# A change to a kernel

A Trainium2 kernel in raw Bass. Each change is traced through the code before it is run; then its result is given, and at the end why.

## The inputs

From the reference program:

~~~python
D_MODEL = 1024
BATCH = 1
SEQ = 256
DEPTH = 1
RET_WIDTH = D_MODEL
RET_HEADS = 8
RET_HEAD_DIM = RET_WIDTH // RET_HEADS
RET_CHUNK = 128
ROPE_BASE = 10000.0
LRU_WIDTH = D_MODEL
LRU_BLOCKS = 8
LRU_BLOCK_DIM = LRU_WIDTH // LRU_BLOCKS
LRU_C = 8.0
CONV_WIDTH = 4
MIX_WIDTH = RET_WIDTH + LRU_WIDTH
IN_SPLITS = (RET_WIDTH, 2 * RET_WIDTH, 3 * RET_WIDTH, 4 * RET_WIDTH, 4 * RET_WIDTH + LRU_WIDTH)
IN_WIDTH = 4 * RET_WIDTH + 2 * LRU_WIDTH
NORM_EPS = 1e-6
D_MIX = D_MODEL
HEAD_DIM = 64
ATTN_WIDTH = D_MIX // 2
CONV_WIDTH_2 = D_MIX // 4
POOL_WIDTH = D_MIX - ATTN_WIDTH - CONV_WIDTH_2
N_ATTN_HEADS = ATTN_WIDTH // HEAD_DIM
POOL_WINDOWS = (2, 4, 8, 16)
N_POOL_GROUPS = len(POOL_WINDOWS)
POOL_GROUP = POOL_WIDTH // N_POOL_GROUPS
CONV_K = 3
MOBA_BLOCK = 256
MOBA_TOP_K = 3
NUM_BUCKETS = 32
MAX_DISTANCE = 1024
D_FF = ((8 * D_MODEL // 3 + 255) // 256) * 256
IN_COLS = 3 * ATTN_WIDTH + 3 * CONV_WIDTH_2 + POOL_WIDTH
DEEPNORM_ALPHA = (2.0 * DEPTH) ** 0.25
def setup_inputs(seed=0):
    out = dict(first_inputs(seed))
    for name, value in second_inputs(seed + 1).items():
        if name != "x":
            out[name + "_2"] = value
    for name, value in third_inputs(seed + 2).items():
        if name != "x":
            out[name + "_3"] = value
    return out
def setup_inputs(seed=0):
    import zlib
    import numpy as np
    out = dict(_drawn_inputs(seed))
    spreads = {}
    factors = {'conv_b': 3.721,
     'gate_a_b': 8.0,
     'gate_x_b': 8.0,
     'mem_norm_3': 8.0,
     'ffn1_norm_3': 5.315,
     'xattn_norm_3': 8.0,
     'ffn2_norm_3': 5.523,
     'rwkv_w1_3': 8.0,
     'rwkv_w2_3': 8.0,
     'rwkv_a0_3': 6.872,
     'rwkv_k_k_3': 8.0,
     'rwkv_k_a_3': 5.341,
     'rwkv_ln_w_3': 6.423,
     'rwkv_ln_b_3': 8.0,
     'gmlp_v_norm_3': 33.467,
     'gmlp_b_s_3': 5.336}
    for name, (base, spread) in spreads.items():
        noise = np.random.default_rng([zlib.crc32(name.encode()), seed]).standard_normal(out[name].shape)
        drawn = base * np.exp(spread * noise) if base else spread * noise
        out[name] = __import__('jax').numpy.asarray(drawn.astype(out[name].dtype))
    for name, factor in factors.items():
        out[name] = (out[name] * factor).astype(out[name].dtype)
    return out
~~~

## The kernel

This version passes the check below. Parts that the changes do not touch are left out, as marked.

~~~python
import math
from contextlib import ExitStack
import numpy as np
import concourse.bass as bass
from concourse import mybir
F32 = mybir.dt.float32
ALU = mybir.AluOpType
ACT = mybir.ActivationFunctionType
AX = mybir.AxisListType
P = 128
T = 256
C = 1024
# ... lines 13 to 30 left out
    unit, bank, out = 0, 0, {}
    for name, np_, nd in stages:
        out[name] = (unit, bank)
        unit, bank = unit + np_ + nd, bank + np_
# ... lines 35 to 51 left out
def constants():
# ... lines 53 to 60 left out
    out["mean_h"] = (half / 64.0).astype(f)
    out["centre_h"] = (np.eye(P, dtype=f) - out["mean_h"]).astype(f)
# ... lines 63 to 128 left out
class Ctx:
    def __init__(self, nc, ctx, io):
        self.nc, self.io = nc, io
        self.S = Sems(nc, ctx)
# ... lines 133 to 141 left out
        self.eps = sb("eps", [P, 4])
# ... lines 143 to 157 left out
        self.ps = ctx.enter_context(nc.psum_tensor("ps", [P, 8, 512], F32))
    def p(self, name, j=0, n=1):
        return self.par[:, PCOL[name] + j:PCOL[name] + j + n]
    def c(self, name):
        a, b = CCOL[name]
        return self.con[:, a:b]
# ... lines 164 to 231 left out
def d_unit(c, pe, n, x2, first, last, j=None, before={}):
    c.wait_loaded(pe, n, j)
    w = c.ring[:, n % UNITS, :].rearrange("p (k n) -> p k n", k=2)
    for m in range(KB):
        if m in before:
            before[m]()
        for k in range(2):
            mm = c.nc.tensor.matmul(c.ps[:, 4 + m // 2, (m % 2) * T:(m % 2) * T + T],
                                    w[:, k, m * P:m * P + P], x2(k),
                                    start=first and k == 0 and m % 2 == 0, stop=last and k == 1,
# ... lines 242 to 255 left out
def try_root(c, act, n):
    c.nc.scalar.activation(c.std[:, 0:1], c.eps[:, 0:1], ACT.Sqrt).then_inc(c.S["std_tried"], 1)
# ... lines 258 to 271 left out
def rms_root(c, act, k):
    act.wait_ge(c.S["mean_sq_ready"], k + 1)
    c.nc.scalar.activation(c.std[:, 0:T], c.ps[:, 4, 0:T], ACT.Sqrt, bias=c.eps[:, 0:1])\
        .then_inc(c.S["std_ready"], 1)
def lone_root(c, act, k):
    act.wait_ge(c.S["mean_sq_ready"], k + 1)
    c.nc.scalar.activation(c.small[:, 232:234], c.ps[:, 4, 0:2], ACT.Sqrt, bias=c.eps[:, 0:1])\
# ... lines 279 to 285 left out
    mm = c.nc.tensor.matmul
# ... lines 287 to 294 left out
        ins = mm(c.ps[:, 4, T + n * P:T + n * P + P], c.small[:, 234 + n:235 + n].to_broadcast([P, P]), c.c("ident"),
                 start=True, stop=True)
# ... lines 297 to 300 left out
        mm = c.nc.tensor.matmul(c.ps[:, 4, 0:T], c.c("mean_c"), c.sq[:, b, :], start=b == 0, stop=b == 1)
# ... lines 302 to 409 left out
def prepare_weights(c, pool, name, part=slice(None)):
    S, v = c.S, c.nc.gpsimd
    i = FAST_ORDER.index(name)
    end = FAST_Z[FAST_ORDER[i + 1]] if i + 1 < len(FAST_ORDER) else len(FAST_UNIT)
    for z in range(FAST_Z[name], end)[part]:
# ... lines 415 to 433 left out
def fast_products(c, pe, n, z, pairs, xs, ts, g, first, last, before_t=None, token_major=False,
                  before_last=None, between=None):
    mm = c.nc.tensor.matmul
# ... lines 437 to 443 left out
    for b, group in enumerate((("p1", "p2", "p6", "p3"), ("p5", "p7", "p4"))):
        if b and between:
            between()
        for i, p in enumerate(group):
            if p == "p6" and before_t:
                before_t()
            for j, k in enumerate(pairs):
# ... lines 451 to 453 left out
                ins = mm(fast_bank(c, g, b)[:, i * P:i * P + P], *(sides[::-1] if token_major else sides),
                         start=first and i == 0 and j == 0, stop=last and j == len(pairs) - 1,
# ... lines 456 to 463 left out
    S = c.S
# ... lines 465 to 506 left out
def copy_first(c, act, g):
    act.wait_ge(c.S["fast_bank0"], g + 1)
    c.nc.scalar.activation(first_product(c, g), fast_bank(c, g, 0)[:, 0:P], ACT.Copy).then_inc(c.S["fast_p1"], 1)
def fast_scalar(c, act, name, f):
    S, nc = c.S, c.nc
    _, q0 = PLAN[name]
    g = FAST_G[name]
    def first(g):
        copy_first(c, act, g)
    for i in range(FFI):
        if i == 0:
            c.wait_read(act, q0)
        else:
            first(g)
# ... lines 521 to 525 left out
        if i:
            first(g + 1)
# ... lines 528 to 531 left out
    for b in range(4):
        first(g + b)
# ... lines 534 to 539 left out
    v, S = c.nc.vector, c.S
# ... lines 541 to 565 left out
    S, v = c.S, c.nc.vector
# ... lines 567 to 596 left out
    S, r = c.S, RESID.index(name)
# ... lines 598 to 625 left out
NK = {name: i for i, name in enumerate(NORMS)}
# ... lines 627 to 635 left out
HR = {name: 4 * i + 4 for i, name in enumerate(RESID)}
DPROJ = ["b1_out", "b2_out", "b2_ffn"] + [n for n in RESID[1:] if n not in ("gm_out", "l0_xo", "l1_xo")]
def b1_scalar(c, act):
    S, nc, W = c.S, c.nc, c.work
# ... lines 640 to 647 left out
    def lru_gates(n):
# ... lines 649 to 652 left out
        bank = c.ps[:, 6 + n % 2, :]
        nc.scalar.activation(tmp[:, 0, :], bank[:, 0:T], ACT.Tanh, scale=0.5,
                             bias=c.small[:, 64 + n:65 + n]).then_inc(S["b1_gate_r"], 1)
        nc.scalar.activation(tmp[:, 1, :], bank[:, T:2 * T], ACT.Tanh, scale=0.5,
                             bias=c.small[:, 72 + n:73 + n]).then_inc(S["b1_gate_i"], 1)
        act.wait_ge(S["b1_gate_r"], n + 1)
        for s, (col, f) in enumerate(((80, ACT.Exp), (88, ACT.Tanh), (80, ACT.Tanh), (96, ACT.Exp))):
            nc.scalar.activation(tmp[:, 2 + s, :], tmp[:, 0, :], f, scale=c.small[:, col + n:col + n + 1],
                                 bias=c.small[:, col + n:col + n + 1]).then_inc(S["b1_gate_ready"], 1)
    n0, q0 = PLAN["b1_q"]
    for u in range(8):
# ... lines 664 to 666 left out
        else:
            copy_first(c, act, u - 2)
# ... lines 669 to 679 left out
    for u in range(4):
        copy_first(c, act, 6 + u)
# ... lines 682 to 698 left out
    nc.scalar.activation(W[7][:, :, :], W[7][:, :, :], ACT.Sqrt).then_inc(S["b1_lru_act"], 1)
    for p in range(5):
        gate(2 * p if p < 4 else 7)
        if p > 0:
            act.wait_ge(S["b1_var"], p)
            nc.scalar.activation(W[9][:, 2 * p - 2:2 * p, :],
                                 c.ps[:, 7, :].rearrange("p (m t) -> p m t", m=2), ACT.Sqrt,
                                 bias=c.eps[:, 0:1]).then_inc(S["b1_var_read"], 1)
# ... lines 707 to 716 left out
    S, nc, W = c.S, c.nc, c.work
# ... lines 718 to 816 left out
def b1_vector(c, dve, ch):
    S, nc, W = c.S, c.nc, c.work
    v = nc.vector
    for i, e in enumerate((EPS, 1e-5, 64e-5)):
        ch.step(v.memset(c.eps[:, i:i + 1], e))
# ... lines 822 to 976 left out
            lru_out(1)
    lru_out(2)
    lru_out(3)
    add_residual(c, dve, "b1_out", PLAN["b1_out"][0] + 7, 1.0)
    rms_vector(c, dve, "b1_out", c.h)
ALPHA = 2.0 ** 0.25
def at(v, step, j):
    return v if j is None else j * step + v
def ln_tensor(c, pe, k):
    S, mm = c.S, c.nc.tensor.matmul
    def mean():
        pe.wait_ge(S["ln_sum"], 6 * k + 3)
        for b in range(2):
            ins = mm(c.ps[:, 4, 0:T], c.c("mean_c"), c.sq[:, b, :], start=b == 0, stop=b == 1)
        ins.then_inc(S["ln_mean"], 1)
    def variance():
        pe.wait_ge(S["ln_sum"], 6 * k + 6)
        for b in range(2):
            ins = mm(c.ps[:, 5, 0:T], c.c("mean_c"), c.sq[:, b, :], start=b == 0, stop=b == 1)
        ins.then_inc(S["ln_var"], 1)
    mem_unit(c, pe, 4 * k, between=mean)
    mem_unit(c, pe, 4 * k + 1, between=variance)
    mem_unit(c, pe, 4 * k + 2)
    mem_unit(c, pe, 4 * k + 3)
LN_SQUARES = (None, 6, 7, 5)
def ln_square(c, b):
    if b == 0:
        return c.sq[:, 0:2, :]
    return c.ps[:, LN_SQUARES[b], :].rearrange("p (m t) -> p m t", m=2)
def ln_rstd(c):
    return c.ps[:, 4, T:2 * T]
def ln_scalar(c, act, k):
    S = c.S
    A = c.nc.scalar.activation
    g = FAST_G[("mem_k", "mem_v")[k]]
    for b in range(4):
        act.wait_ge(S["ln_centred"], 8 * k + 2 * b + 2)
        A(ln_square(c, b), c.h[:, 2 * b:2 * b + 2, :], ACT.Square).then_inc(S["ln_sq"], 1)
    copy_first(c, act, g)
    act.wait_ge(S["ln_var"], k + 1)
    A(c.std[:, 0:T], c.ps[:, 5, 0:T], ACT.Sqrt, bias=c.eps[:, 1:2]).then_inc(S["ln_std"], 1)
    def kept(u):
        if k == 0:
            return
        act.wait_ge(S["fast_read"], g + u + 1)
        A(token_view(c.work[9])[:, :, u * 256:u * 256 + 256].rearrange("p t (i n) -> p i t n", i=2),
          c.hid[:, u % 2, :].rearrange("p (i t n) -> p i t n", i=2, t=2), ACT.Copy).then_inc(S["mem_v_kept"], 1)
    def shifted(b):
        act.wait_ge(S["ln_scaled"], 8 * k + b + 1)
# ... lines 1026 to 1034 stand in the diff
            gains(c, NK["l0_ffn1"], b // 2)
    kept(1)
    for u in (2, 3):
        copy_first(c, act, g + u)
        kept(u)
def ln_vector(c, dve, k, n, gain, ch):
    S, v = c.S, c.nc.vector
    for b in range(4):
        if k == 0:
            wait_bank(c, dve, "b2_out", n, b)
            new = c.ps[:, 4 + b, :]
        else:
            g, new = FAST_G["b2_ffn"] + 2 * FFI + b, c.t1[:, b % 2, :]
            fast_sum(c, dve, g, new, lambda: wait_bank(c, dve, "b2_ffn", n, b), ch)
            dve.wait_ge(S["fast_read"], g + 1)
        v.scalar_tensor_tensor(
            out=c.h[:, 2 * b:2 * b + 2, :], in0=c.h[:, 2 * b:2 * b + 2, :], scalar=ALPHA,
            in1=new.rearrange("p (m t) -> p m t", m=2), op0=ALU.mult, op1=ALU.add)\
            .then_inc(S["ln_x"], 1)
        if b:
            dve.wait_ge(S["ln_x"], 4 * k + b + 1)
            if b > 1:
                dve.wait_ge(S["ln_sum"], 6 * k + b - 1)
            v.tensor_tensor(c.sq[:, 0:2, :], c.h[:, 0:2, :] if b == 1 else c.sq[:, 0:2, :],
                            c.h[:, 2 * b:2 * b + 2, :], ALU.add).then_inc(S["ln_sum"], 1)
    dve.wait_ge(S["ln_mean"], k + 1)
    for b in range(KB):
        v.tensor_tensor(c.h[:, b, :], c.h[:, b, :], c.ps[:, 4, 0:T], ALU.subtract)\
            .then_inc(S["ln_centred"], 1)
    for b in range(1, 4):
        dve.wait_ge(S["ln_sq"], 4 * k + b + 1)
        if b > 1:
            dve.wait_ge(S["ln_sum"], 6 * k + 3 + b - 1)
        v.tensor_tensor(c.sq[:, 0:2, :], c.sq[:, 0:2, :], ln_square(c, b), ALU.add).then_inc(S["ln_sum"], 1)
    name = ("mem_k", "mem_v")[k]
    g0, n0 = FAST_G[name], PLAN[name][0]
    def summed(u):
        out = c.hid[:, u % 2, :] if k else c.work[8][:, 2 * u:2 * u + 2, :].rearrange("p j t -> p (j t)")
        if k and u >= 2:
            dve.wait_ge(S["mem_v_kept"], u - 1)
        fast_sum(c, dve, g0 + u, out, lambda: c.wait_done(dve, n0 + u), ch)
    def scaled(b):
        v.scalar_tensor_tensor(out=c.h[:, b, :], in0=c.h[:, b, :], scalar=c.p(gain, b), in1=ln_rstd(c),
                               op0=ALU.mult, op1=ALU.mult).then_inc(S["ln_scaled"], 1)
    def folded_in(b):
        add_squares(c, dve, NK["l0_ffn1"], b)
    summed(0)
    dve.wait_ge(S["ln_std"], k + 1)
    ch.step(v.reciprocal(ln_rstd(c), c.std[:, 0:T]))
# ... lines 1084 to 1100 left out
    W = c.work
# ... lines 1102 to 1116 left out
    S, nc, V, mm = c.S, c.nc, b2_views(c), c.nc.tensor.matmul
# ... lines 1118 to 1187 left out
        ins = mm(c.ps[:, 5, b * T:b * T + T], c.wpool[:, b, :], V.pooled[:, b, :], start=True, stop=True)
# ... lines 1189 to 1203 left out
    name, S = "mem_k" if u < 4 else "mem_v", c.S
# ... lines 1205 to 1218 left out
def b2_scalar(c, act):
    S, nc, V = c.S, c.nc, b2_views(c)
# ... lines 1221 to 1235 left out
    for s in range(11):
        if s < 8:
            act.wait_ge(S["b2_max"], s + 1)
            lg = V.logit[s % 4]
            nc.scalar.activation(lg[:, 0:P], lg[:, 0:P], ACT.Exp, bias=c.small[:, 2 * s:2 * s + 1],
                                 accum_out=c.small[:, 32 + 2 * s:33 + 2 * s]).then_inc(S["b2_exp"], 1)
            nc.scalar.activation(lg[:, P:384], lg[:, P:384], ACT.Exp, bias=c.small[:, 2 * s + 1:2 * s + 2],
# ... lines 1243 to 1262 left out
def b2_vector(c, dve, ch):
    S, nc, V = c.S, c.nc, b2_views(c)
# ... lines 1265 to 1273 left out
    bias = c.table
# ... lines 1275 to 1302 left out
    for s in range(9):
# ... lines 1304 to 1313 left out
        if s < 8:
# ... lines 1315 to 1318 left out
            v.scalar_tensor_tensor(out=lg, in0=c.ps[:, 4 + s % 2, 0:384], scalar=0.125, in1=bias[:, s, :],
# ... lines 1320 to 1337 left out
        ins = v.tensor_scalar(V.mix[:, 6 + b, :], c.ps[:, 5, b * T:b * T + T], c.p("pool_scale_2", b), None,
                              ALU.mult)
# ... lines 1340 to 1353 left out
def conv_scalar(c, act, V):
    S, nc = c.S, c.nc
    n0, q0 = PLAN["b2_ffn"]
    def tap0(i, g):
# ... lines 1358 to 1360 left out
        for m in range(2):
            nc.scalar.activation(V.cv[2 * g + i % 2][:, m, :], src[:, m * T:m * T + T], ACT.Identity,
                                 scale=conv_column(c, "ffn_conv_w_2", 2, i, g, m),
                                 bias=conv_column(c, "ffn_conv_b_2", 0, i, g, m)).then_inc(S["b2_tap0"], 1)
# ... lines 1365 to 1367 left out
    for i in range(FFI):
        copy_first(c, act, FAST_G["b2_ffn"] + 2 * i)
# ... lines 1370 to 1372 left out
        copy_first(c, act, FAST_G["b2_ffn"] + 2 * i + 1)
# ... lines 1374 to 1378 left out
    for b in range(4):
        copy_first(c, act, FAST_G["b2_ffn"] + 2 * FFI + b)
def conv_vector(c, dve, V, ch):
    S, v = c.S, c.nc.vector
# ... lines 1383 to 1445 left out
    S, nc, W, mm = c.S, c.nc, c.work, c.nc.tensor.matmul
# ... lines 1447 to 1513 left out
def xattn_scalar(c, act, i, r):
    S, nc, W = c.S, c.nc, c.work
# ... lines 1516 to 1521 left out
    copy_first(c, act, g0)
# ... lines 1523 to 1529 left out
    for s in range(7):
        if s == 3:
            probabilities_kept(1)
        if s < 4:
            act.wait_ge(S["x_max"], 4 * i + s + 1)
            for n in range(2):
                nc.scalar.activation(W[2][:, 2 * s + n, :], c.bank(q0 + s)[:, n * T:n * T + T], ACT.Exp,
                                     scale=1.0 / 16, bias=c.small[:, 4 * s + n:4 * s + n + 1],
                                     accum_out=c.small[:, 32 + 4 * s + n:33 + 4 * s + n])\
                    .then_inc(S["x_exp"], 1)
        if s == 1:
            copy_first(c, act, g0 + 1)
# ... lines 1542 to 1550 left out
    for b in range(4):
        copy_first(c, act, g0 + 2 + b)
# ... lines 1553 to 1556 left out
    S, W, v, m = c.S, c.work, c.nc.vector, c.small
# ... lines 1558 to 1609 left out
    S, W, mm = c.S, c.work, c.nc.tensor.matmul
# ... lines 1611 to 1662 left out
def gmlp_scalar(c, act):
    S, nc, W = c.S, c.nc, c.work
# ... lines 1665 to 1674 left out
    for u in range(8):
        copy_first(c, act, g0 + u)
# ... lines 1677 to 1687 left out
    nc.scalar.activation(c.small[:, 4:6], c.small[:, 2:4], ACT.Sqrt).then_inc(S["gm_std"], 1)
    def gelu(u):
        copy_first(c, act, g0 + 8 + u)
# ... lines 1691 to 1709 left out
    for b in range(4):
        copy_first(c, act, g0 + 14 + b)
# ... lines 1712 to 1714 left out
def gmlp_vector(c, dve, ch):
    S, W, v, m = c.S, c.work, c.nc.vector, c.small
# ... lines 1717 to 1741 left out
    for part in range(4):
        for n in range(2):
            sl = (slice(None), slice(2 * part, 2 * part + 2), slice(None))
# ... lines 1745 to 1794 left out
def rw_views(c):
    W = c.work
# ... lines 1797 to 1799 left out
    class V:
# ... lines 1801 to 1809 left out
        low, inv = W[2], W[6]
        invt_parts = (blocks(c.hid[:, :, :].rearrange("p a b -> p (a b)")), blocks(tab[:, 0:1024]))
        zed_parts = tuple(blocks(t[:, :, :].rearrange("p a b -> p (a b)")) for t in (c.th, c.t1))
        gk = gv = x1 = W[1]
        rk, rb, a1, mt, rt = W[0], W[4], c.sq, W[2], W[7]
        state = [t.rearrange("p (b i) -> p b i", b=8) for t in (c.th[:, 0, :], c.th[:, 1, :], c.t1[:, 0, :])]
        pend = c.small[:, 160:192].rearrange("p (b n) -> p b n", b=8)
        neg_ka = c.small[:, 192:200]
    return V
def rw_invt(V, b):
    return V.invt_parts[b // 4][:, b % 4, :]
def rw_zed(V, b):
    return V.zed_parts[b // 4][:, b % 4, :]
def half(e):
    return slice(64 * e, 64 * e + 64)
def slot(n, e):
    return slice(128 * n + 64 * e, 128 * n + 64 * e + 64)
def in_bank(b, n, e):
    return slice(256 * (b % 2) + 128 * n + 64 * e, 256 * (b % 2) + 128 * n + 64 * e + 64)
def chunk(ch):
    return slice(64 * ch, 64 * ch + 64)
def problems(g):
    return [(b, n, e, cc) for b in (2 * g, 2 * g + 1) for n in range(2) for e in range(2) for cc in range(2)]
def rw_flat(x):
    return x.rearrange("p b (s t) -> p (b s) t", t=64)
def rw_split(x):
    return x.rearrange("p b (n r t) -> p r (b n) t", n=2, r=2)
def two_banks(c, first, step, i, width):
    banks = c.ps[:, first:first + step + 1:step, 0:4 * width]
    return banks.rearrange("p r (s x) -> p r s x", x=width)[:, :, :, 64 * i:64 * i + 64]
def solve_step(kind, l, i):
    return 8 * (l - 1) + {"t": (1, 2, 4, 5), "z": (3, 6), "q": (7, 8)}[kind][i]
def mask_step(kind, l, g):
    return 8 * (l - 1) + {"z": 0, "q": 4}[kind] + g + 1
def solve_banks(l):
    return (0, 4) if l % 2 else (4, 0)
def halves(j):
    return [(b, n, e, cc) for b in range(4 * j, 4 * j + 4) for n in range(2) for e in range(2) for cc in range(2)]
def at_slot(b, n):
    return slice(128 * (b % 4) + 64 * n, 128 * (b % 4) + 64 * n + 64)
def bonus_bank(p):
    return 0 if p else 6
def vt_bank(g):
    return (3, 4, 5, 0)[g]
def gv_bank(g):
    return (4, 5, 2, 3)[g]
def post_bank(g):
    return (4, 6, 0, 2)[g]
def solved_bank(c, bank):
# ... lines 1859 to 1864 stand in the diff
    ident = c.c("ident")
    pe.wait_ge(S["h_ready"], HR["l0_ffn1"] - 1)
    lone_tensor(c, pe, NK["l0_mix"])
    n0, q0 = PLAN["rw_r"]
    first_two_units(c, pe, n0, q0, W[1], S["rw_mix"])
    for u in range(2, 4):
        p_unit(c, pe, n0 + u, q0 + u, W[1])
    pe.wait_ge(S["lora_loaded"], 80)
    pe.wait_ge(S["rw_mix"], 48)
    for k in range(KB):
        mm(c.ps[0:64, 4, 0:T], V.lora1[:, k, 0:64], W[4][:, k, :], start=k == 0, stop=k == KB - 1)
        mm(c.ps[64:128, 4, 0:T], V.lora1[:, k, 64:128], W[5][:, k, :], start=k == 0, stop=k == KB - 1)
    for k in range(KB):
        i = k % 4
        mm(c.ps[32 * i:32 * i + 32, 6, 0:T], V.lora1[:, k, 256:288], W[6][:, k, :], start=k < 4, stop=k >= 4)
    for k in range(KB):
        ins = mm(c.ps[:, 5, 0:T], V.lora1[:, k, 128:256], W[6][:, k, :], start=k == 0, stop=k == KB - 1)
    ins.then_inc(S["rw_lora_mm"], 1)
    def gate_tail():
        pe.wait_ge(S["rw_lora_g"], 1)
        mm(c.ps[:, 7, 0:T], c.c("sum_4"), c.sq[:, 4, :], start=True, stop=True).then_inc(S["rw_lora_mm"], 1)
    def low_rank(p):
        if p == 0:
            pe.wait_ge(S["rw_lora_act"], 4)
            pe.wait_ge(S["rw_lora_g"], 3)
        else:
            pe.wait_ge(S["rw_z_read"], 6 * p)
        blocks = [(4 + 2 * i, slice((2 * p + i) * P, (2 * p + i) * P + P)) for i in range(2)]
        for b0, o in blocks:
            mm(c.ps[:, b0, 0:T], V.lora_wa[0:64, o], c.sq[0:64, 0, :], start=True, stop=True)
            mm(c.ps[:, b0 + 1, 0:T], V.lora_wa[64:128, o], c.sq[64:128, 0, :], start=True, stop=True)
        for b0, o in blocks:
            mm(c.ps[:, b0, T:2 * T], V.lora_g[:, o], c.sq[:, 1, :], start=True, stop=False, skip_group_check=True)
        for i, (b0, o) in enumerate(blocks):
            rows = slice(32 * i, 32 * i + 32)
            mm(c.ps[:, b0, T:2 * T], V.lora_gt[rows, o], c.sq[rows, 2, :], start=False, stop=True,
               skip_group_check=True).then_inc(S["rw_z_mm"], 1)
    def head_sums(g):
        pe.wait_ge(S["rw_kk_sq"], g + 1)
        if g == 0:
            pe.wait_ge(S["rw_z_read"], 24)
        for b in (2 * g, 2 * g + 1):
            ins = mm(c.ps[:, 4 + g, (b % 2) * T:(b % 2) * T + T], c.c("sum_h"), V.norm[:, b, :], start=True, stop=True)
        ins.then_inc(S["rw_kk_sum"], 1)
    n0, q0 = PLAN["rw_k"]
    inside, behind = ((), (1,), (3,), ()), ((0,), (2,), (), ())
    for u in range(4):
        p_unit(c, pe, n0 + u, q0 + u, W[2], between=gate_tail if u == 0 else lambda: [low_rank(p) for p in inside[u]])
        for p in behind[u]:
            low_rank(p)
        if u > 1:
            head_sums(2 * u - 4)
            if u == 2:
                head_sums(1)
    n0, q0 = PLAN["rw_v"]
    for u in range(4):
        p_unit(c, pe, n0 + u, q0 + u, W[3])
        if u == 0:
            head_sums(3)
# ... lines 1924 to 1930 stand in the diff
        ins.then_inc(S["rw_rk_sum"], 1)
    pe.wait_ge(S["rw_norm"], 4)
    bonus_sum(0)
    for u in range(4):
        c.wait_read(pe, PLAN["rw_v"][1] + u)
    for g in range(4):
        for b in (2 * g, 2 * g + 1):
            for n in range(2):
                ins = mm(c.ps[:, vt_bank(g), in_bank(b, n, 0).start:in_bank(b, n, 1).stop],
                         W[2][:, b, n * P:n * P + P], c.c("centre_h"), start=True, stop=True)
        ins.then_inc(S["rw_vt_mm"], 1)
    for p in range(4):
        two = (2 * p, 2 * p + 1)
        every = problems(p)
        if p:
            bonus_sum(p)
        pe.wait_ge(S["rw_tilde"], 4 * p + 2)
        for b, n, e, cc in every:
            ch = 2 * n + cc
            ins = mm(c.ps[half(cc), 1 + e, 128 * (b % 2) + 64 * n:128 * (b % 2) + 64 * n + 64],
                     W[0][half(e), b, chunk(ch)], W[4][half(e), b, chunk(ch)], start=True, stop=True)
        ins.then_inc(S["rw_pair"], 1)
        pe.wait_ge(S["rw_tilde"], 4 * p + 3)
        if p == 0:
            pe.wait_ge(S["rw_copied"], 2)
        else:
            pe.wait_ge(S["rw_masked"], p)
            pe.wait_ge(S["rw_mats"], 3 * p - 2)
        for b, n, e, cc in every:
            ch = 2 * n + cc
            out = c.ps[half(cc), 3 + e, 256 * (b % 2) + 128 * n:256 * (b % 2) + 128 * n + 128]
# ... lines 1962 to 1969 stand in the diff
        ins.then_inc(S["rw_pair"], 1)
        pe.wait_ge(S["rw_bonus"], p + 1)
        if p == 0:
            pe.wait_ge(S["rw_copied"], 4)
        for b in two:
            for n in range(2):
                ins = tr(c.ps[:, 0, in_bank(b, n, 0).start:in_bank(b, n, 1).stop], W[0][:, b, n * P:n * P + P], ident)
        ins.then_inc(S["rw_pair"], 1)
        pe.wait_ge(S["rw_tilde"], 4 * p + 4)
        if p:
            pe.wait_ge(S["rw_mats"], 3 * p)
        for b, n, e, cc in every:
            ch = 2 * n + cc
            out = c.ps[half(cc), 6 + e, 256 * (b % 2) + 128 * n:256 * (b % 2) + 128 * n + 128]
            ins = mm(out.rearrange("p (a t) -> p a t", a=2), W[1][half(e), b, chunk(ch)],
                     c.big[half(e), 0:8:7, b, chunk(ch)], start=True, stop=True)
        ins.then_inc(S["rw_pair"], 1)
        pe.wait_ge(S["rw_copied"], 4 + 4 * p + 2)
        for b in two:
            for n in range(2):
                ins = tr(c.ps[:, 5, in_bank(b, n, 0).start:in_bank(b, n, 1).stop], W[1][:, b, n * P:n * P + P], ident)
        ins.then_inc(S["rw_pair"], 1)
    for g in range(4):
        if g == 0:
            pe.wait_ge(S["rw_mats"], 10)
        elif g == 1:
            pe.wait_ge(S["rw_copied"], 4 + 16)
        elif g == 3:
            pe.wait_ge(S["rw_mats"], 12)
        for b, n, e, cc in problems(g):
            ins = mm(c.ps[half(cc), gv_bank(g), in_bank(b, n, e)], V.gk[half(cc), b, slot(n, e)], V.vt[half(cc), b, slot(n, e)],
                     start=True, stop=True)
        ins.then_inc(S["rw_post_mm"], 1)
    for l in range(1, 6):
        turned, z_base = solve_banks(l)
        for j in range(2):
            if l == 1:
                pe.wait_ge(S["rw_eye"], 2 * j + 2)
                if j == 1:
                    pe.wait_ge(S["rw_copied"], 24)
                    pe.wait_ge(S["rw_mats"], 12)
            for g in (2 * j, 2 * j + 1):
                if l > 1:
                    pe.wait_ge(S["rw_inv"], mask_step("q", l - 1, g))
                for b in (2 * g, 2 * g + 1):
                    for n in range(2):
                        ins = tr(c.ps[:, turned + g, in_bank(b, n, 0).start:in_bank(b, n, 1).stop],
                                 V.inv[:, b, n * P:n * P + P], ident)
                ins.then_inc(S["rw_solve_mm"], 1)
            if l == 1 and j == 0:
                pe.wait_ge(S["rw_copied"], 20 + 2)
# ... lines 2021 to 2024 left out
        for j in range(2):
            pe.wait_ge(S["rw_copied"], 24 + 4 * (l - 1) + 2 * j + 2)
# ... lines 2027 to 2039 left out
    for g in range(4):
        pe.wait_ge(S["rw_copied"], 44 + g + 1)
        pe.wait_ge(S["rw_post"], 0 + g + 1)
        for b, n, e, cc in problems(g):
            ch = 2 * n + cc
            out = c.ps[half(e), post_bank(g) + cc, 256 * (b % 2) + 128 * n:256 * (b % 2) + 128 * n + 128]
            ins = mm(out.rearrange("p (a t) -> p a t", a=2), V.a1[half(cc), b, slot(n, e)],
                     c.big[half(cc), 3:5, b, slot(n, e)], start=True, stop=True)
        ins.then_inc(S["rw_post_mm"], 1)
    def y_products(j, left, right, first=False):
        for b in range(4 * j, 4 * j + 4):
            for n in range(2):
                for e in range(2):
                    for cc in range(2):
                        at = 128 * (b % 4) + 64 * n
                        ins = mm(c.ps[half(e), 4 + 2 * j + cc, at:at + 64], left[half(cc), b, slot(n, e)],
                                 right[half(cc), b, slot(n, e)], start=first and b % 4 == 0 and n == 0,
                                 stop=False, skip_group_check=True)
        return ins
    def s_products(ch, left, right, first=False):
        n, cc = ch // 2, ch % 2
        for b in range(KB):
            for e in range(2):
                ins = mm(c.ps[half(e), ch, 64 * b:64 * b + 64], left[half(cc), b, slot(n, e)],
                         right[half(cc), b, slot(n, e)], start=first and b == 0,
                         stop=ch == 0 and not first, skip_group_check=True)
        return ins
    def s_base(ch):
        s_products(ch, V.kt, V.vt, True)
        s_products(ch, V.bt, V.x1).then_inc(S["rw_q" if ch == 0 else "rw_s_base"], 1)
    def s_carry(ch):
        pe.wait_ge(S["rw_s_base"], ch)
        pe.wait_ge(S["rw_state"], ch)
        for b in range(KB):
            for e in range(2):
                ins = mm(c.ps[half(e), ch, 64 * b:64 * b + 64], V.mt[half(e), b, chunk(ch)],
                         V.state[ch - 1][half(e), b, :], start=False, stop=True, skip_group_check=True)
        ins.then_inc(S["rw_q"], 1)
    def y_state(ch, j):
        n, cc = ch // 2, ch % 2
        for b in range(4 * j, 4 * j + 4):
            for e in range(2):
                at = 128 * (b % 4) + 64 * n
                ins = mm(c.ps[half(e), 4 + 2 * j + cc, at:at + 64], V.state[ch - 1][half(e), b, :],
                         V.rt[half(e), b, chunk(ch)], start=False, stop=True, skip_group_check=True)
        return ins
    pe.wait_ge(S["rw_copied"], 48 + 2)
    pe.wait_ge(S["rw_post"], 4 + 2)
    y_products(0, V.vt, V.rk, True)
# ... lines 2089 to 2107 stand in the diff
        y_state(3, j).then_inc(S["rw_y"], 1)
# ... lines 2109 to 2116 stand in the diff
        first_d_unit(c, pe, n0 + u, lambda k: W[7][:, 2 * u + k, :], S["rw_out"], 2 * u)
    for u in range(2, 4):
        pe.wait_ge(S["rw_out"], u + 3)
        d_unit(c, pe, n0 + u, lambda k: W[7][:, 2 * u + k, :], False, u == 3)
def rw_scalar(c, act):
    S, nc, W, V = c.S, c.nc, c.work, rw_views(c)
    A = nc.scalar.activation
    lone_root(c, act, NK["l0_mix"])
    def projected(name, u, dst):
        n0, q0 = PLAN[name]
        c.wait_done(act, n0 + u)
        c.read(A(dst[:, 2 * u:2 * u + 2, :], c.bank(q0 + u).rearrange("p (m t) -> p m t", m=2), ACT.Copy), q0 + u)
    def all_done(name):
        for u in range(4):
            c.wait_done(act, PLAN[name][0] + u)
    def root(g):
        act.wait_ge(S["rw_kk_sum"], g + 1)
        A(V.norm[:, 2 * g:2 * g + 2, :], c.ps[:, 4 + g, :].rearrange("p (m t) -> p m t", m=2),
          ACT.Sqrt).then_inc(S["rw_norm"], 1)
    def less_one(b):
        act.wait_ge(S["rw_z_read"], 3 * b + 2)
        A(W[6][:, b, :], W[4][:, b, :], ACT.Identity, scale=c.p("rwkv_k_a_3", b), bias=V.neg_ka[:, b:b + 1])\
            .then_inc(S["rw_ka"], 1)
    def low_rank(b):
        b0 = 4 + 2 * (b % 2)
        act.wait_ge(S["rw_z_mm"], b + 1)
        A(V.rate[:, b, :], c.ps[:, b0, 0:T], ACT.Sigmoid, bias=c.p("rwkv_w0_3", b)).then_inc(S["rw_z_read"], 1)
        A(W[4][:, b, :], c.ps[:, b0 + 1, 0:T], ACT.Sigmoid, bias=c.p("rwkv_a0_3", b)).then_inc(S["rw_z_read"], 1)
        A(W[5][:, b, :], c.ps[:, b0, T:2 * T], ACT.Copy).then_inc(S["rw_z_read"], 1)
        less_one(b)
    for u in range(4):
        projected("rw_r", u, W[7])
    act.wait_ge(S["rw_lora_mm"], 1)
    A(c.sq[:, 4, :], c.ps[:, 6, 0:T], ACT.Copy).then_inc(S["rw_lora_g"], 1)
    A(c.sq[0:64, 0, :], c.ps[0:64, 4, 0:T], ACT.Tanh).then_inc(S["rw_lora_act"], 1)
    A(c.sq[64:128, 0, :], c.ps[64:128, 4, 0:T], ACT.Copy).then_inc(S["rw_lora_act"], 1)
    A(c.sq[:, 3, :], c.ps[:, 5, 0:T], ACT.Tanh, scale=0.5).then_inc(S["rw_lora_g"], 1)
    act.wait_ge(S["rw_lora_mm"], 2)
    A(c.sq[:, 5, :], c.ps[:, 7, 0:T], ACT.Tanh, scale=0.5).then_inc(S["rw_lora_g"], 1)
    def key(u):
        projected("rw_k", u, W[1])
        act.wait_ge(S["rw_kk"], 2 * u + 2)
        A(V.norm[:, 2 * u:2 * u + 2, :], W[0][:, 2 * u:2 * u + 2, :], ACT.Square).then_inc(S["rw_kk_sq"], 1)
    all_done("rw_r")
    key(0)
    for b in (0, 1, 2, 3):
        low_rank(b)
    key(1)
    for b in (4, 5, 6, 7):
# ... lines 2166 to 2174 left out
    def exps(p):
        pair = slice(2 * p, 2 * p + 2)
        act.wait_ge(S["rw_rk"], 2 * p + 2)
        if p >= 2:
            act.wait_ge(S["rw_tilde"], 4 * (p - 1))
        A(V.grow[p % 2], c.xn[:, pair, :], ACT.Exp, scale=DECAY_SCALE).then_inc(S["rw_exp"], 1)
        A(c.xn[:, pair, :], c.xn[:, pair, :], ACT.Exp, scale=-DECAY_SCALE).then_inc(S["rw_exp"], 1)
    def evict(p):
        pair = slice(2 * p, 2 * p + 2)
        act.wait_ge(S["rw_bonus"], p + 1)
        act.wait_ge(S["rw_pair"], 6 * p + 1)
        A(rw_split(V.low[:, pair, :]), two_banks(c, 1, 1, 0, 64), ACT.Copy).then_inc(S["rw_copied"], 1)
        for dst, bank, v in ((V.bt, 5, 3), (V.at, 0, 4), (V.kt, 5, 6)):
            act.wait_ge(S["rw_pair"], 6 * p + v)
            A(dst[:, pair, :], c.ps[:, bank, :].rearrange("p (b x) -> p b x", b=2), ACT.Copy)\
                .then_inc(S["rw_copied"], 1)
    exps(0)
    exps(1)
    projected("rw_v", 1, W[2])
    projected("rw_v", 2, W[2])
    exps(2)
    exps(3)
    projected("rw_v", 3, W[2])
    for g in range(4):
        act.wait_ge(S["rw_vt_mm"], g + 1)
        act.wait_ge(S["rw_keyed"], g + 1)
        A(V.vt[:, 2 * g:2 * g + 2, :], c.ps[:, vt_bank(g), :].rearrange("p (b x) -> p b x", b=2), ACT.Copy)\
            .then_inc(S["rw_copied"], 1)
    for p in range(4):
        evict(p)
    for g in range(4):
        act.wait_ge(S["rw_post_mm"], 0 + g + 1)
        A(V.gv[:, 2 * g:2 * g + 2, :], c.ps[:, gv_bank(g), :].rearrange("p (b x) -> p b x", b=2), ACT.Copy)\
            .then_inc(S["rw_copied"], 1)
    for l in range(1, 6):
        for g in range(4):
            act.wait_ge(S["rw_solve_mm"], solve_step("t", l, g))
            A(V.invt_parts[g // 2][:, 2 * (g % 2):2 * (g % 2) + 2, :],
              c.ps[:, solve_banks(l)[0] + g, :].rearrange("p (b x) -> p b x", b=2), ACT.Copy)\
                .then_inc(S["rw_copied"], 1)
    for g in range(4):
        act.wait_ge(S["rw_post_mm"], 4 + g + 1)
        A(both_solved(c, 2 * g), solved_bank(c, post_bank(g)), ACT.Copy, scale=-1.0).then_inc(S["rw_copied"], 1)
    for g in range(4):
        act.wait_ge(S["rw_post"], 4 + g + 1)
        A(rw_split(V.mt[:, 2 * g:2 * g + 2, :]), two_banks(c, post_bank(g), 1, 0, 128), ACT.Copy)\
            .then_inc(S["rw_copied"], 1)
    try_root(c, act, 3)
    for i, (j, cc) in enumerate(((0, 0), (1, 0), (0, 1), (1, 1))):
# ... lines 2224 to 2235 stand in the diff
        v.scalar_tensor_tensor(out=W[1 + i][:, b, :], in0=W[0][:, b, :],
                               scalar=c.p("rwkv_mu_3", 8 * m + b), in1=c.pad[:, b, 1:T + 1],
                               op0=ALU.mult, op1=ALU.add).then_inc(S["rw_mix"], 1)
    ch.step(v.memset(c.pad[:, :, 0:1], 0.0))
    rstd = lone_recip(c, dve, NK["l0_mix"])
    dve.wait_ge(S["xg_ready"], 8 * GAINED.index("l0_mix") + 8)
    for b in range(KB):
        v.tensor_tensor(c.pad[:, b, 1:T + 1], c.xg[:, b, :], rstd, ALU.mult).then_inc(S["xn_ready"], 1)
        dve.wait_ge(S["xn_ready"], 8 * NK["l0_mix"] + b + 1)
        ch.step(v.tensor_tensor(W[0][:, b, :], c.pad[:, b, 0:T], c.pad[:, b, 1:T + 1], ALU.subtract))
        mix(0, 0, b)
    for i, m in ((1, 2), (2, 3), (3, 1), (4, 4), (5, 5)):
        for b in range(KB):
            mix(i, m, b)
    ch.step(v.tensor_scalar(V.neg_ka, c.p("rwkv_k_a_3", 0, 8), -1.0, None, ALU.mult))
    dve.wait_ge(S["rw_lora_g"], 2)
    v.tensor_scalar(c.sq[:, 1, :], c.sq[:, 3, :], 1.0, 0.5, ALU.add, ALU.mult).then_inc(S["rw_lora_act"], 1)
    dve.wait_ge(S["rw_lora_g"], 3)
    v.tensor_scalar(c.sq[:, 2, :], c.sq[:, 5, :], 1.0, 0.5, ALU.add, ALU.mult).then_inc(S["rw_lora_act"], 1)
    def unit_keys(g):
        sl = (slice(None), slice(2 * g, 2 * g + 2), slice(None))
        dve.wait_ge(S["rw_norm"], g + 1)
        dve.wait_ge(S["rw_kk_sq"], g + 1)
        ch.step(v.tensor_scalar(V.norm[sl], V.norm[sl], 1e-12, None, ALU.max))
        ch.step(v.reciprocal(V.norm[sl], V.norm[sl]))
        v.tensor_tensor(W[0][sl], W[0][sl], V.norm[sl], ALU.mult).then_inc(S["rw_keyed"], 1)
    def scaled_keys(u):
        c.wait_read(dve, PLAN["rw_k"][1] + u)
        for b in (2 * u, 2 * u + 1):
            v.tensor_scalar(W[0][:, b, :], W[1][:, b, :], c.p("rwkv_k_k_3", b), None, ALU.mult)\
                .then_inc(S["rw_kk"], 1)
    _, qr = PLAN["rw_r"]
    for u in range(4):
        c.wait_read(dve, qr + u)
    dve.wait_ge(S["rw_mix"], 48)
    def key_free(b):
        dve.wait_ge(S["rw_z_read"], 3 * b + 2)
        c.wait_read(dve, PLAN["rw_k"][1] + b // 2)
        ch.step(v.tensor_tensor_scan(c.xn[:, b, :], c.c("reset"), V.rate[:, b, :], 0.0, ALU.mult, ALU.add))
        dve.wait_ge(S["rw_ka"], b + 1)
        ch.step(v.scalar_tensor_tensor(out=W[1][:, b, :], in0=W[6][:, b, :], scalar=1.0,
                                       in1=W[1][:, b, :], op0=ALU.add, op1=ALU.mult))
        v.scalar_tensor_tensor(out=W[6][:, b, :], in0=W[7][:, b, :], scalar=c.p("rwkv_r_k_3", b),
                               in1=W[1][:, b, :], op0=ALU.mult, op1=ALU.mult).then_inc(S["rw_rk"], 1)
    def keyed(p):
        sl = (slice(None), slice(2 * p, 2 * p + 2), slice(None))
        dve.wait_ge(S["rw_keyed"], p + 1)
        dve.wait_ge(S["rw_ka"], 2 * p + 2)
# ... lines 2284 to 2306 left out
    def mats(p):
# ... lines 2308 to 2312 left out
        v.tensor_tensor(rw_split(V.rb[sl]), two_banks(c, 3, 1, 1, 128), masked("upto"), ALU.mult)\
# ... lines 2314 to 2318 left out
        v.tensor_tensor(rw_split(V.gk[sl]), two_banks(c, 6, 1, 0, 128), masked("before"), ALU.mult)\
# ... lines 2320 to 2340 left out
    for p in range(4):
        mats(p)
        if p < 3:
            bonus(p + 1)
    def two_blocks(first, g):
        return c.ps[:, first + 2 * (g // 2):first + 2 * (g // 2) + 2, 256 * (g % 2):256 * (g % 2) + 256]\
            .rearrange("p r (s t) -> p r s t", t=64)
    for l in range(1, 6):
        turned, z_base = solve_banks(l)
        level = masked(f"level{LEVELS[l]}")
        for j in range(2):
            dve.wait_ge(S["rw_solve_mm"], solve_step("z", l, j))
            for g in (2 * j, 2 * j + 1):
                x = rw_split(V.zed_parts[j][:, 2 * (g % 2):2 * (g % 2) + 2, :])
                v.tensor_tensor(x, two_blocks(z_base, g), level, ALU.mult).then_inc(S["rw_inv"], 1)
        for j in range(2):
            dve.wait_ge(S["rw_solve_mm"], solve_step("q", l, j))
            for g in (2 * j, 2 * j + 1):
                x = rw_split(V.inv[:, 2 * g:2 * g + 2, :])
                v.tensor_tensor(x, x, two_blocks(turned, g), ALU.subtract).then_inc(S["rw_inv"], 1)
        if l < 5:
            for b in (2 * l - 2, 2 * l - 1):
                ch.step(v.scalar_tensor_tensor(out=V.bonus[:, b, :], in0=V.bonus[:, b, :],
                                               scalar=c.p("rwkv_ln_b_3", b), in1=W[5][:, b, :],
                                               op0=ALU.add, op1=ALU.mult))
                ch.step(v.tensor_scalar(W[5][:, b, :], W[5][:, b, :], c.p("rwkv_ln_w_3", b), None, ALU.mult))
    for g in range(4):
        dve.wait_ge(S["rw_post_mm"], 4 + g + 1)
        v.tensor_scalar(both_solved(c, 2 * g + 1), solved_bank(c, post_bank(g) + 1), -1.0, None, ALU.mult)\
            .then_inc(S["rw_post"], 1)
    for g in range(4):
        dve.wait_ge(S["rw_post_mm"], 8 + g + 1)
        x = rw_split(V.rt[:, 2 * g:2 * g + 2, :])
        v.tensor_tensor(x, x, two_banks(c, post_bank(g), 1, 1, 128), ALU.add).then_inc(S["rw_post"], 1)
    for i in range(3):
        end = V.pend[:, :, i:i + 1].to_broadcast([P, 8, 64])
        q = c.ps[:, i, :].rearrange("p (b i) -> p b i", b=8)
        dve.wait_ge(S["rw_q"], i + 1)
        if i == 0:
            v.tensor_tensor(V.state[0], q, end, ALU.mult).then_inc(S["rw_state"], 1)
        else:
            ch.step(v.tensor_tensor(V.state[i], V.state[i - 1], q, ALU.add))
            v.tensor_tensor(V.state[i], V.state[i], end, ALU.mult).then_inc(S["rw_state"], 1)
        dve.wait_ge(S["rw_state"], i + 1)
    for i, (j, cc) in enumerate(((0, 0), (1, 0), (0, 1), (1, 1))):
        dve.wait_ge(S["rw_y_sq"], i + 1)
        gate = rw_split(W[5][:, 4 * j:4 * j + 4, :])[:, cc]
        v.tensor_tensor(gate, gate, c.ps[:, 4 + 2 * j + cc, :].rearrange("p (s t) -> p s t", t=64), ALU.mult)\
# ... lines 2389 to 2397 stand in the diff
    add_residual(c, dve, "rw_out", PLAN["rw_out"][0] + 3, 1.0)
def b3_scalar(c, act):
    rms_root(c, act, NK["l0_ffn1"])
    fast_scalar(c, act, "l0_ffn1", 1)
    rw_scalar(c, act)
    xattn_scalar(c, act, 0, RESID.index("rw_out"))
    ffn3(c, "l0_ffn2", 2)[0](act)
    ffn3(c, "l1_ffn1", 3)[0](act)
    gmlp_scalar(c, act)
    xattn_scalar(c, act, 1, None)
    ffn3(c, "l1_ffn2", 4)[0](act)
    lone_root(c, act, NK["final"])
def b3_tensor(c, pe):
    ffn3(c, "l0_ffn1", 1)[1](pe)
    pe.wait_ge(c.S["late_loaded"], 32)
    rw_tensor(c, pe)
    xattn_tensor(c, pe, 0)
    ffn3(c, "l0_ffn2", 2)[1](pe)
    ffn3(c, "l1_ffn1", 3)[1](pe)
    gmlp_tensor(c, pe)
    xattn_tensor(c, pe, 1)
    ffn3(c, "l1_ffn2", 4)[1](pe)
    pe.wait_ge(c.S["h_ready"], HR["l1_ffn2"] - 1)
    lone_tensor(c, pe, NK["final"])
def b3_vector(c, dve, ch):
    ffn3(c, "l0_ffn1", 1)[2](dve, ch)
    rw_vector(c, dve, ch)
    xattn_vector(c, dve, 0, ch)
    ffn3(c, "l0_ffn2", 2)[2](dve, ch)
    ffn3(c, "l1_ffn1", 3)[2](dve, ch)
    gmlp_vector(c, dve, ch)
    xattn_vector(c, dve, 1, ch)
    ffn3(c, "l1_ffn2", 4)[2](dve, ch)
    rstd = lone_recip(c, dve, NK["final"])
    dve.wait_ge(c.S["xg_ready"], 8 * GAINED.index("final") + 8)
    rstd = rstd.rearrange("p (a t) -> p a t", a=1).to_broadcast([P, 2, T])
    for b in range(4):
        c.nc.vector.tensor_tensor(c.h[:, 2 * b:2 * b + 2, :], c.xg[:, 2 * b:2 * b + 2, :], rstd, ALU.mult)\
            .then_inc(c.S["xn_ready"], 1)
def skewed(flat, offset, n):
    return bass.AP(tensor=flat.tensor, offset=flat.offset + offset,
                   ap=[[383, P], [P * 384, 8], [1, n]])
def build(nc, x, params, consts, late_consts, stream, decay, gates, rel_bias, w_pool, bias_rows, mem, lora1,
          lora_wa, lora_g, spatial, spatial_b, out):
    with ExitStack() as ctx:
        c = Ctx(nc, ctx, None)
        S = c.S
        c.spatial, c.spatial_b, c.decay = spatial, spatial_b, decay
# ... lines 2446 to 2467 left out
        def _(act):
            act.dma_start(c.con[:, 0:N_COMMON], consts[:, 0:N_COMMON]).then_inc(S["common_loaded"], 16)
            act.wait_ge(S["b1_pad"], 1)
            nc.scalar.activation(c.std[:, 0:1], c.eps[:, 0:1], ACT.Sqrt).then_inc(S["std_tried"], 1)
# ... lines 2472 to 2613 left out
~~~

## The check

Each version is built for the chip and then run in the instruction-level simulator with its race detector on. The run must end, and the outputs must be finite and agree with the reference within bounds. A version can fail by a data race, a semaphore race, a deadlock, NaN or inf, wrong values, a read of memory that it has not written, or a refusal by the build. The simulator fills memory that was never written with NaN and refuses most reads of bytes that still belong to an earlier tile. The race detector takes semaphore waits and drains, with what follows from them, as order. Queue order serves between TensorE's matmuls and transposes, except in the row-tile case below; on another engine it does not order a compute instruction's write after an earlier compute instruction's read, whatever the distance. It also counts as data races, when nothing orders them, two engines on one PSUM bank and 32-partition quadrant, reads included; two matmuls from different row tiles of one tiling mode into one bank and quadrant; and two Pool instructions in which different Q7 cores both read or both write the same 16 partitions, the cores being counted from each operand's start partition. A wait on an engine's compute instruction covers its earlier compute instructions. Most reads of SBUF or PSUM bytes last written under another tensor's name are refused, padding included.

## Change 1, to the kernel above

~~~diff
--- before.py
+++ after.py
@@ -1026,9 +1026,11 @@
         A(c.h[:, b, :], c.h[:, b, :], ACT.Identity, bias=c.p(("ln1_b_2", "ln2_b_2")[k], b)).then_inc(S["ln_out"], 1)
     kept(0)
     for b in range(KB):
-        if b == 4:
+        if b == 4 and k == 0:
             copy_first(c, act, g + 1)
         shifted(b)
+        if b == 3 and k == 1:
+            copy_first(c, act, g + 1)
         if k and b % 2:
             act.wait_ge(S["ln_out"], 8 * k + b + 1)
             squares(c, NK["l0_ffn1"], b // 2, c.h)
@@ -1859,6 +1861,7 @@
     return c.ps[:, bank, :].rearrange("p (s i t) -> p s i t", i=2, t=64)
 def both_solved(c, b):
     return c.big[:, 1:NWORK + 1:NWORK - 1, b, :].rearrange("p i (s t) -> p s i t", t=64)
+HEAD_ROOTS = [(0, 1), (1, 1), (2, 2), (4, 2), (6, 2)]
 def rw_tensor(c, pe):
     S, nc, W, V, mm = c.S, c.nc, c.work, rw_views(c), c.nc.tensor.matmul
     tr = nc.tensor.transpose
@@ -1924,7 +1927,7 @@
     def bonus_sum(p):
         pe.wait_ge(S["rw_rk"], 2 * p + 2)
         if p:
-            pe.wait_ge(S["rw_copied"], 4 + 4 * p)
+            pe.wait_ge(S["rw_copied"], 4 + 4 * (p - 1) + 3)
         for b in (2 * p, 2 * p + 1):
             ins = mm(c.ps[:, bonus_bank(p), (b % 2) * T:(b % 2) * T + T], c.c("sum_h"), W[6][:, b, :],
                      start=True, stop=True)
@@ -1962,8 +1965,7 @@
             ins = mm(out.rearrange("p (a t) -> p a t", a=2), W[4][half(e), b, chunk(ch)],
                      c.big[half(e), 0:8:7, b, chunk(ch)], start=True, stop=True)
         ins.then_inc(S["rw_pair"], 1)
-        if p == 0:
-            pe.wait_ge(S["rw_copied"], 3)
+        pe.wait_ge(S["rw_copied"], 4 + 4 * p if p else 3)
         for b in two:
             for n in range(2):
                 ins = tr(c.ps[:, 5, in_bank(b, n, 0).start:in_bank(b, n, 1).stop], W[4][:, b, n * P:n * P + P], ident)
@@ -2089,19 +2091,18 @@
     pe.wait_ge(S["rw_copied"], 48 + 3)
     pe.wait_ge(S["rw_post"], 4 + 3)
     s_base(0)
+    s_base(1)
     y_products(1, V.vt, V.rk, True)
-    s_base(1)
     pe.wait_ge(S["rw_copied"], 48 + 4)
     pe.wait_ge(S["rw_post"], 4 + 4)
     s_carry(1)
     s_base(2)
-    y_products(0, V.x1, V.rb)
+    y_products(0, V.x1, V.rb).then_inc(S["rw_y_base"], 1)
     s_carry(2)
     y_products(1, V.x1, V.rb).then_inc(S["rw_y_base"], 1)
-    pe.wait_ge(S["rw_y_base"], 1)
     for j in range(2):
+        pe.wait_ge(S["rw_y_base"], j + 1)
         y_state(1, j)
-    for j in range(2):
         y_state(2, j).then_inc(S["rw_y"], 1)
     pe.wait_ge(S["rw_state"], 3)
     for j in range(2):
@@ -2109,8 +2110,8 @@
     for g in range(4):
         pe.wait_ge(S["rw_y_sq"], 3 + g // 2)
         for b in (2 * g, 2 * g + 1):
-            ins = mm(c.ps[:, g, (b % 2) * T:(b % 2) * T + T], c.c("mean_h"), W[6][:, b, :], start=True, stop=True)
-        ins.then_inc(S["rw_var"], 1)
+            mm(c.ps[:, g, (b % 2) * T:(b % 2) * T + T], c.c("mean_h"), W[6][:, b, :], start=True, stop=True)\
+                .then_inc(S["rw_var"], 1)
     n0, _ = PLAN["rw_out"]
     pe.wait_ge(S["rw_gated"], 4)
     for u in range(2):
@@ -2224,12 +2225,12 @@
         act.wait_ge(S["rw_y"], i + 1)
         A(rw_split(W[6][:, 4 * j:4 * j + 4, :])[:, cc], c.ps[:, 4 + 2 * j + cc, :].rearrange("p (s t) -> p s t", t=64),
           ACT.Square).then_inc(S["rw_y_sq"], 1)
-    def head_root(g):
-        act.wait_ge(S["rw_var"], g + 1)
-        A(W[2][:, 2 * g:2 * g + 2, :], c.ps[:, g, :].rearrange("p (m t) -> p m t", m=2), ACT.Sqrt,
-          bias=c.eps[:, 2:3]).then_inc(S["rw_gn_std"], 1)
-    for g in range(4):
-        head_root(g)
+    def head_root(b, n):
+        act.wait_ge(S["rw_var"], b + n)
+        A(W[2][:, b:b + n, :], c.ps[:, b // 2, b % 2 * T:(b % 2 + n) * T].rearrange("p (m t) -> p m t", m=n),
+          ACT.Sqrt, bias=c.eps[:, 2:3]).then_inc(S["rw_gn_std"], 1)
+    for b, n in HEAD_ROOTS:
+        head_root(b, n)
 def rw_vector(c, dve, ch):
     S, W, V, v = c.S, c.work, rw_views(c), c.nc.vector
     def mix(i, m, b):
@@ -2389,9 +2390,12 @@
             .then_inc(S["rw_gated"], 1)
     dve.wait_ge(S["rw_gated"], 4)
     for g in range(4):
-        dve.wait_ge(S["rw_gn_std"], g + 1)
+        if g:
+            dve.wait_ge(S["rw_gn_std"], g + 2)
         for part in ((slice(2 * g, 2 * g + 1), slice(2 * g + 1, 2 * g + 2)) if g < 2 else (slice(2 * g, 2 * g + 2),)):
             sl = (slice(None), part, slice(None))
+            if g == 0:
+                dve.wait_ge(S["rw_gn_std"], part.start + 1)
             ch.step(v.reciprocal(W[2][sl], W[2][sl]))
             ch.step(v.tensor_tensor(W[5][sl], W[5][sl], W[2][sl], ALU.mult))
             v.tensor_tensor(W[7][sl], W[5][sl], V.bonus[sl], ALU.add).then_inc(S["rw_out"], 1)
~~~

### Trace

1. Hunks in order.
- H1, `ln_scalar`: for k == 1, `copy_first(c, act, g + 1)` moves from the top of trip b == 4 to just after `shifted(3)`. Touches `fast_bank0`, `fast_p1`, `ln_out`, `fast_bank(c, g+1, 0)`.
- H2: new constant `HEAD_ROOTS = [(0,1),(1,1),(2,2),(4,2),(6,2)]`.
- H3, `bonus_sum`: the `rw_copied` wait drops from 4+4p to 4+4(p-1)+3; bank 0 for p > 0.
- H4: before the W[4] transposes into bank 5, the `rw_copied` wait becomes 4+4p for p > 0, 3 for p == 0.
- H5: `s_base(1)` moves ahead of `y_products(1, V.vt, V.rk, True)`; `rw_y_base` gets two increments; `y_state(1, j)` and `y_state(2, j)` share one loop. Banks 1, 4 to 7.
- H6: `rw_var` is incremented per matmul (8 in all, before 4); banks 0 to 3.
- H7: `head_root(b, n)` reads half or whole banks into W[2]; `rw_gn_std` gets 5 increments.
- H8: vector waits on `rw_gn_std` renumbered.

2. H1. For k == 1 the copy now precedes only `act.wait_ge(S["ln_out"], 8*k+b+1)`, `squares` and `gains` of b == 3. `copy_first` keeps its own wait, `fast_bank0 >= g+2`. The order of `fast_p1` increments is unchanged. Can TensorE's group g+1 depend on the squares or gains of b == 3? `mem_unit` is left out, so this is not settled from the printed lines. The hunk shows no fault.

3. H3. `rw_copied` counts on ScalarE: 1 to 4 are the `V.vt` copies; `evict(p)` gives 4+4p+1 (low, banks 1 and 2), +2 (bt, bank 5), +3 (at, bank 0), +4 (kt, bank 5). `bonus_sum(p)` writes bank 0; its last ScalarE reader is the `V.at` copy of `evict(p-1)`, count 4+4(p-1)+3: 7, 11, 15 for p = 1, 2, 3. The new wait equals these. The vector reader of the earlier bonus in bank 0 is covered by `pe.wait_ge(S["rw_bonus"], p + 1)` of the trip before. For p = 1 the vt copy from bank 0 (`vt_bank(3)`, count 4) is below 7. Closed.

4. What did the old wait 4+4p cover besides? The kt copy of p-1 out of bank 5. The writes that now come before it in trip p: banks 1 and 2 (low copy, count 4+4(p-1)+1, covered by 7, 11, 15), and banks 3 and 4 (`rw_masked`, `rw_mats` waits unchanged). The next write to bank 5 is the W[4] transpose, and H4 puts `rw_copied >= 4+4p` (8, 12, 16) in front of it. The kt copy waits on `rw_pair >= 6(p-1)+6`, issued in the trip before, so no cycle forms. The count 4+4p is still waited on inside trip p, so later consumers keep their cover.

5. H5, order of `s_base(1)`. It writes bank 1, read earlier by the `post_bank(2)+1` consumers: `rw_post` 4+3 and `rw_copied` 48+3, both waited just above `s_base(0)`. `y_products(1, ...)` writes banks 6 and 7 (`post_bank(1)`), covered by the same waits. `s_base(1)` has cc = 1, so its operands lie in `half(1)`; bank 1's next writer is `s_carry(1)`, behind `rw_s_base >= 1`. The `start` flags per bank are unchanged. No conflict arises.

6. H5, row tiles in banks 4 to 7. `y_products(j)` writes bank 4+2j+cc from row tile `half(cc)`; `y_state` writes the same banks from row tile `half(e)` into output partitions `half(e)`. Queue order does not serve across row tiles of one tiling mode in one bank and quadrant, so a wait or an explicit drain is needed. Trip j = 0 waits `rw_y_base >= 1`, met only by the last matmul of `y_products(0, V.x1, V.rb)`; trip j = 1 waits 2, from `y_products(1, V.x1, V.rb)`. Each covers the earlier TensorE instructions. `y_state(1, j)` writes banks 5, 7; `y_state(2, j)` banks 4, 6; `rw_y` keeps the order (0,0), (1,0), (0,1), (1,1) that ScalarE expects. `V.state[1]` is covered by `rw_state >= 2` in `s_carry(2)`. After `rw_y` = 1 ScalarE reads bank 4 while TensorE runs `y_state(1,1)` on bank 7 and `y_state(2,1)` on bank 6: different banks. Bank 5 is read only at `rw_y >= 3`, after `y_state(3, 0)`. This hunk holds.

7. H6 and H7, by hand. TensorE, g = 0: waits `rw_y_sq >= 3`, then
- b = 0: `mm(c.ps[:, 0, 0:256], ...)`, `rw_var` becomes 1;
- b = 1: `mm(c.ps[:, 0, 256:512], ...)`, `rw_var` becomes 2.
ScalarE, `head_root(0, 1)`: `act.wait_ge(S["rw_var"], 1)`, then reads `c.ps[:, 0, 0:256]` on all 128 partitions. `head_root(1, 1)`: waits 2, reads `c.ps[:, 0, 256:512]`. Then (2,2) waits 4, reads bank 1 whole; (4,2) waits 6, bank 2; (6,2) waits 8, bank 3. The last four wait for every write to their bank, and shapes match `W[2][:, b:b+n, :]`.

8. Is the read of `head_root(0, 1)` ordered against the matmul of b = 1? The read waits on value 1 only, the matmul of b = 0. The matmul of b = 1 has no wait between it and b = 0, so it does not wait for ScalarE. Could ScalarE's earlier waits already imply b = 1 done? Before `head_root` it waits on `rw_y` up to 4 and runs four squares; `rw_y` increments come from matmuls issued before the variance loop, so they do not cover b = 1. Both accesses span bank 0, partitions 0 to 127, all four quadrants. The Trainium skill, "PSUM — Partial Sum Buffer", states that a TensorE write and a ScalarE read on one bank and quadrant collide even at disjoint columns, and the check counts this as a data race. In the old code `rw_var >= g+1` came from the last matmul of the bank. The pair is unordered on every schedule.

9. H8. `rw_gn_std`: 1 for block 0, 2 for block 1, 3 for blocks 2 and 3, 4 for 4 and 5, 5 for 6 and 7. g = 0 waits `part.start + 1` = 1, 2; g = 1, 2, 3 wait 3, 4, 5. All match. The vector reciprocal on `W[2][:, 0:1]` runs beside ScalarE's write of `W[2][:, 1:2]`: disjoint SBUF bytes.

10. Weighing. H3, H4, H5 and H8 close on printed waits; H1 rests partly on unseen lines and shows nothing. The one fault found is the ScalarE Sqrt on bank 0 columns 0:256 against the TensorE matmul into bank 0 columns 256:512, with no semaphore between them. It is certain, and nothing earlier is seen to fail. The forecast is a data race by PSUM bank conflict.

Verdict before the run: it fails with a data race (chance of passing: 6 in 100).

### Result

The version failed with a data race.

~~~text
PsumBankConflict: PSUM bank conflict (core 0): Activation READ(ps) and the earlier PE WRITE(ps) both use PSUM bank 0, partitions 0-31, and nothing orders them: the earlier instruction is PE instruction #4800 and engine Activation is only synchronized with PE instructions through #4799.
Prior Instruction I-6959 :  PE Matmult out=[dt.float32@ps_set+256:[[4096, 128], [1, 256]]] in=[dt.float32@sb_work_set+12544:[[22528, 128], [1, 256]], dt.float32@sb_con_set+384:[[2688, 128], [1, 128]]] start_tensor_calc=True stop_tensor_calc=True tile_size=(128, 128) tile_position=(0, 0)  update:S[rw_var]++1
Current Instruction I-1038 : ACT Activation wait:S[rw_var]>=1 out=[dt.float32@sb_work_set+4096:[[22528, 128], [1, 256]]] in=[dt.float32@ps_set:[[4096, 128], [1, 256]], dt.float32@sb_eps_set+2:[[4, 128], [1, 1]], 1, 0] func=ActivationFunctionType.Sqrt  update:S[rw_gn_std]++1
~~~

## Trying a fix

Step 8 found it: the Activation's `rw_var>=1` covers PE #4799, while PE #4800 writes `ps_set+256` in bank 0. `head_root(0, 1)` must wait for both matmuls of bank 0, hence for 2; the other four calls already cover their banks.

~~~diff
--- before.py
+++ after.py
@@ -2227,5 +2227,5 @@
           ACT.Square).then_inc(S["rw_y_sq"], 1)
     def head_root(b, n):
-        act.wait_ge(S["rw_var"], b + n)
+        act.wait_ge(S["rw_var"], max(b + n, 2))
         A(W[2][:, b:b + n, :], c.ps[:, b // 2, b % 2 * T:(b % 2 + n) * T].rearrange("p (m t) -> p m t", m=n),
           ACT.Sqrt, bias=c.eps[:, 2:3]).then_inc(S["rw_gn_std"], 1)
~~~

With the wait at 2, both variance matmuls into bank 0 precede the first root, and the next TensorE write goes to bank 1. The value 2 is reached without ScalarE's help, so no cycle arises, and the five `rw_gn_std` increments stay. The remaining risk is a second fault that this one hid, in the earlier bonus wait or where unprinted lines relied on the old order of `ln_scalar`; most printed waits close. Chance of passing: 85 in 100.

The patched version passed the check.

The run confirms that the wait at 2 removes the conflict; on a chip it was not run. It cures the fault, with no other place to mend. Given up is the first root's overlap with the second matmul, so no root waits on an odd count any more and one increment per bank would order the same; the split root stays. The forecast's "without ScalarE's help" is false: TensorE first waits `rw_y_sq`, which ScalarE's squares increment. Those squares stand before the first root in ScalarE's program, so there is still no cycle. No run tested the other hunks alone.

## Why change 1 failed

The rule comes from the Trainium skill, "PSUM — Partial Sum Buffer": two engines on one bank and quadrant collide, even at disjoint columns. Before the change, `ins.then_inc(S["rw_var"], 1)` sat on the last matmul of each bank, so each root waited for both halves.

A chip would be harmed where the two overlap: that page reports `PSUM_COLLISION` with status 1004 and mostly wrong data for the colliding reader (not run).

The trace in hindsight. Step 8 decided it, from the counts of step 7, and both hold.

Step 2 rested on left-out lines (`mem_unit`); step 3 rested partly on the unprinted `bonus` for what `rw_bonus` covers, so step 10 went too far in saying that H3 closes on printed waits. The patched version alters only the wait in `head_root`, so the moved `copy_first`, the `rw_copied` waits, the `rw_y_base` order and the `rw_gn_std` waits stand in it. Its pass settles those doubts for the simulator only. The trace named no second fault, and none appeared.

To carry over. When a semaphore increment moves from the last matmul of a PSUM bank to each matmul so that a reader can start earlier, check whether a later matmul, one that the value waited on does not cover and that does not itself wait for the reader, still writes the same bank and quadrant. Disjoint columns do not separate the two engines.
